# A change to a kernel

A Trainium2 kernel in raw Bass. Each change is traced through the code before it is run; then its result is given, and at the end why.

## The inputs

From the reference program:

~~~python
D_MODEL = 2048
BATCH = 1
SEQ = 256
DEPTH = 2
N_A = DEPTH // 2
N_B = DEPTH - N_A
A_QK_DIM = 128
A_V_DIM = 2 * A_QK_DIM
A_HEADS = D_MODEL // A_V_DIM
A_WIDTH = A_HEADS * A_V_DIM
B_HEAD_DIM = 128
B_HEADS = D_MODEL // B_HEAD_DIM
B_WIDTH = B_HEADS * B_HEAD_DIM
BLOCK = 128
NEG = -1e30
EPS = 1e-5
DN_ALPHA = (2.0 * DEPTH) ** 0.25
DN_BETA = (8.0 * DEPTH) ** -0.25
DEPTH_2 = 1
GRID_W = 64
CTX_LEN = 256
N_MIXERS = 2
S5_GROUP = 16
S5_GROUPS = D_MODEL // S5_GROUP
S5_STATE = 64
S5_DT_MIN = 0.001
S5_DT_MAX = 0.1
HG_HEADS = 16
HG_DK = D_MODEL // HG_HEADS
HG_DV = D_MODEL // HG_HEADS
HG_CHUNK = 32
MLP_HIDDEN = 4 * D_MODEL
NORM_EPS = 1e-6
_drawn_inputs = setup_inputs
def setup_inputs(seed=0):
    out = dict(first_inputs(seed))
    for name, value in second_inputs(seed + 1).items():
        if name != "x":
            out[name + "_2"] = value
    return out
def setup_inputs(seed=0):
    import zlib
    import numpy as np
    out = dict(_drawn_inputs(seed))
    spreads = {}
    factors = {'b_mod': 5.731,
     'a_lam_q1': 7.892,
     'a_lam_k1': 8.0,
     'a_lam_q2': 8.0,
     'a_lam_k2': 6.597,
     'a_subln_g': 25.873,
     'kv_b_mod': 8.0,
     'ctx_2': 83.456,
     'c_ctx_2': 158.848,
     'norm_mix_pre_2': 3.799,
     'norm_mix_post_2': 4.011,
     'norm_mlp_pre_2': 3.584,
     'norm_mlp_post_2': 4.133,
     's5_a_re_2': 200.0,
     's5_a_im_2': 3.732,
     's5_log_dt_2': 4.764,
     's5_b_re_2': 4.348,
     's5_b_im_2': 4.294,
     's5_c_re_2': 4.315,
     's5_c_im_2': 4.269}
    for name, (base, spread) in spreads.items():
        noise = np.random.default_rng([zlib.crc32(name.encode()), seed]).standard_normal(out[name].shape)
        drawn = base * np.exp(spread * noise) if base else spread * noise
        out[name] = __import__('jax').numpy.asarray(drawn.astype(out[name].dtype))
    for name, factor in factors.items():
        out[name] = (out[name] * factor).astype(out[name].dtype)
    return out
~~~

## The kernel

This version passes the check below. Parts that the changes do not touch are left out, as marked.

~~~python
import math
from contextlib import ExitStack
import concourse.bass as bass
from concourse import mybir
F32 = mybir.dt.float32
F32R = mybir.dt.float32r
ALU = mybir.AluOpType
ACT = mybir.ActivationFunctionType
AX = mybir.AxisListType.X
MUL, ADD, SUB, MAX, MIN = ALU.mult, ALU.add, ALU.subtract, ALU.max, ALU.min
D = 2048
KT = 16
# ... lines 13 to 19 left out
GA, GD, GC, GM, GV = (0, 1, 2), (0, 1, 2, 3), (5, 6), (4,), (0, 1, 2, 3, 5, 6)
GL, GT, GO = (0, 1), (2, 3), (2, 3, 5, 6)
class Turns:
    def __init__(self):
        self.at, self.turn, self.had = {}, {}, {}
    def use(self, key, group, dmas=1):
        k = self.turn.get(group, 0)
        self.turn[group] = k + 1
        place = group[k % len(group)]
        self.had[place] = self.had.get(place, 0) + dmas
        self.at[key] = (place, self.had[place])
class Order:
    def __init__(self, sems):
        self.sems, self.n, self.own = sems, {}, None
    def up(self, name):
        self.n[name] = self.n.get(name, 0) + 1
        self.own = (self.sems[name], self.n[name])
        return self.sems[name], 1
# ... lines 38 to 42 left out
MOD_END = {g: max(j for j, (h, _) in enumerate(MODS) if h == g) for g, _ in MODS}
MOD_FIRST = {g: min(j for j, (h, _) in enumerate(MODS) if h == g) for g, _ in MODS}
# ... lines 45 to 59 left out
FRONT = [(kind, 0, p) for kind in ("wout0", "q", "g", "k", "v", "wout1") for p in range(4)]
GLU = [(kind, 0, p) for p in range(4) for kind in ("value", "gate")]
MLP = [(kind, g, p) for g in range(4) for kind in ("in", "out") for p in range(4)]
STEPS = FRONT + GLU + MLP
# ... lines 64 to 69 stand in the diff
def tiles_by(part):
    return TILES_B + -(-(16 * N_PRE - TILES_B) * part // 96)
KK_AFTER = [min(16 * N_PRE, tiles_by(6 * (ch + 1)) + 2) for ch in range(16)]
def mod_done(group):
    return MOD_GROUPS.index(group) + 1
def tables():
    ring, bank = Turns(), Turns()
    slots = tuple(range(NSLOT))
    def load(*key):
        for q in range(4):
            ring.use((*key, q), slots)
    def mod(j):
        load("mod", j)
        bank.use(("mod", j), GM)
    def step(n):
        for q in range(4):
            if (n, q) in DVE_PART:
                ring.use(("mod", *DVE_PART[n, q]), slots)
            ring.use(("step", n, q), slots)
        for b in range(2):
            bank.use(("step", n, b), GD)
    def tile(i):
        pn, k = divmod(i, 16)
        if k == 0:
            for b in range(2):
                bank.use(("proj", pn, b), GD if pn < N_PRE else GL)
        if k % 4 == 0:
            ring.use(("proj", pn, k // 4), slots)
    for i in range(3):
        bank.use(("cols", i), GA)
# ... lines 100 to 144 left out
    for layer in range(2):
# ... lines 146 to 150 left out
        for n in (range(0, N_W1), range(N_W1, N_GLU))[layer]:
# ... lines 152 to 154 left out
            if n == N_K:
                bank.use(("zf",), GC)
# ... lines 157 to 164 left out
        for n in ("nFT", "FN"):
            bank.use((n,), GA)
        for t in range(35):
            if 0 <= t - 3 < 32:
                bank.use(("fo", t - 3), GC)
            if 0 <= t - 2 < 32:
                bank.use(("ft", t - 2), GT)
            if t < 32:
                bank.use(("fs", t), GL)
            if t in MOD_AT_B:
                mod(MOD_AT_B[t])
    bank.use(("ss", 1), GC)
    for pc in range(8):
        bank.use(("u", 1, pc), GC)
    for f in range(2):
        for i in range(8):
            ring.use(("ms", f, i), slots)
            bank.use(("vl", f, i), GV)
    for f in range(2):
        for i in range(4):
            for i2 in (i, i + 4):
                ring.use(("cl", f, i2), slots, 2)
            bank.use(("y", f, i), GD)
        for k in range(4 * f, 4 * f + 4):
# ... lines 189 to 197 stand in the diff
    return ring, bank
def build(nc, A, out):
    ctx = ExitStack()
    with ctx:
        ring_t, bank_t = tables()
        names = ["rows", "x", "ctx", "hc", "kk", "lam", "sub", "b", "c", "ar", "ai", "dt", "ms0", "ms1", "cl0", "cl1", "toep", "out", "bcg", "bcb",
                 "zf", "x_out", "x_back", "te0", "te1", "te2", "te3", "st0", "st1", "st2", "p0", "p1", "p2", "p3", "x1",
                 "dve", "act", "pool",
                 "ident", "cin", "cexp", "cact", "dtexp", "lam_cols", "scol", "mod_sum", "mod_bias", "Bbar", "taken", "half",
# ... lines 207 to 213 stand in the diff
        EMPTIED = [ctx.enter_context(nc.semaphore(f"bank{i}_emptied")) for i in range(7)]
        def landed(*key):
            i, n = ring_t.at[key]
            return LANDED[i], 16 * n
# ... lines 218 to 220 left out
        def emptied(*key):
            i, n = bank_t.at[key]
            return EMPTIED[i], n
        def fill(*key):
            return FILLED[bank_t.at[key][0]], 1
        def bank(*key):
            return banks[bank_t.at[key][0]]
        sb = lambda name, n: ctx.enter_context(nc.sbuf_tensor(name, [128, n], F32))
# ... lines 229 to 233 left out
        sm = sb("sm", 16 * 128)
        ident = sb("ident", 128)
# ... lines 236 to 238 left out
        st = sb("st", 256)
# ... lines 240 to 267 left out
        kk_d = nc.dram_tensor("corners", [128, 3840], F32).ap()
# ... lines 269 to 296 left out
        for name, src, n in vecs:
# ... lines 298 to 376 left out
        xv = tok2(0)
# ... lines 378 to 413 left out
        tz = sm[:, 1088:1120].rearrange("p (t h) -> p t h", t=2)
        zz = sm[:, 1120:1152].rearrange("p (t h) -> p t h", t=2)
        nFT = sm[:, 1408:1664]
        FN = sm[:, 1664:1696].rearrange("p (t h) -> p t h", t=2)
# ... lines 418 to 441 left out
        PHk, PLk, x_raw = DLk, HHk, kmaj(R3)
        PW, PG = HL[:, 1152:1152 + 512 * NT], WHI[:, 0:512 * NG]
        yN = y_mlp[:, :].rearrange("p (t n) -> p t n", t=2)
        aN = N1[:, :].rearrange("p (t n) -> p t n", t=2)
# ... lines 446 to 455 stand in the diff
            return [bank("step", n, b)[:, :] for b in range(2)]
        def whi(h):
            return (AW if h < 8 * N_GLU else WHI)[:, 1024 * (h % 4):1024 * (h % 4) + 1024].rearrange("p (k n) -> p k n", k=2)
        def raw_half(h):
# ... lines 460 to 478 left out
        part_no = {key: i + 1 for i, key in enumerate(part_of)}
        def spent(key):
            kind = key[0]
            if kind == "ms":
                return filled("vl", key[1], key[2])
            if kind == "cl":
                return filled("y", key[1], key[2] % 4)
            if kind == "step":
# ... lines 487 to 492 left out
        def sync_program(sp):
            order = list(ring_t.at)
            held = {}
            def place(*key):
                i = ring_t.at[key][0]
                if i in held:
                    sp.wait_ge(*spent(held[i]))
# ... lines 500 to 502 left out
            def load(key, W, k0, n0, q):
                dst, sem = place(*key, q)
                src = W[k0 + 512 * q:k0 + 512 * q + 512, n0:n0 + 512].rearrange("(k p) n -> p k n", p=128)
                sp.dma_start(dst.rearrange("p (k n) -> p k n", k=4), src).then_inc(sem, 16)
# ... lines 507 to 517 left out
            for dst, src in row_copies:
                sp.dma_start(dst, src).then_inc(S["rows"], 16)
# ... lines 520 to 531 left out
            sp.wait_ge(S["st0"], 16 * 6)
            sp.wait_ge(S["st1"], 16 * 5)
            sp.wait_ge(S["st2"], 16 * 5)
            sp.wait_ge(*filled("proj", 15, 1))
            sp.dma_start(reg(24576, 4096), proj_d[0]).then_inc(S["p0"], 16)
            sp.dma_start(reg(12288, 4096), proj_d[1]).then_inc(S["p1"], 16)
            sp.wait_ge(S["st0"], 16 * 8)
            sp.wait_ge(S["st1"], 16 * 8)
            sp.wait_ge(S["st2"], 16 * 8)
            sp.wait_ge(*filled("bl", 31, 1))
            sp.dma_start(reg(8192, 4096), proj_d[2]).then_inc(S["p2"], 16)
            sp.wait_ge(S["st0"], 16 * 11)
            sp.wait_ge(S["st1"], 16 * 11)
            sp.wait_ge(S["st2"], 16 * 10)
            sp.wait_ge(S["blm"], 32)
            sp.dma_start(reg(4096, 4096), proj_d[3]).then_inc(S["p3"], 16)
# ... lines 548 to 552 left out
            def step(n):
                kind, g, p = STEPS[n]
# ... lines 555 to 570 left out
            for n in range(N_W1, N_GLU):
                step(n)
                if n == N_W1:
                    sp.wait_ge(*filled("fo", 31))
                    sp.wait_ge(S["x_out"], 16)
                    sp.dma_start(reg(0, 4096), x_d).then_inc(S["x_back"], 16)
            sp.wait_ge(S["ms0"], 16 * 16)
            sp.wait_ge(S["ms1"], 16 * 16)
            def toep(f, i):
                e, g0 = toep_at(i), 8 * (8 * f + i)
                sp.dma_start(toep_rows(e), toep_d[:, 128 * g0:128 * g0 + 2048]).then_inc(S[f"te{e}"], 16)
            def cl(f, i):
                for i2 in (i, i + 4):
                    dst, sem = place("cl", f, i2)
                    c0 = 1024 * (8 * f + i2)
                    sp.dma_start(dst[:, 0:1024], cl_d[:, c0:c0 + 1024]).then_inc(sem, 16)
                    sp.dma_start(dst[:, 1024:2048], cl_d[:, 16384 + c0:16384 + c0 + 1024]).then_inc(sem, 16)
            sp.wait_ge(S["cl0"], 16 * 16)
            sp.wait_ge(S["cl1"], 16 * 16)
            sp.wait_ge(S["toep"], 16 * 64)
            sp.wait_ge(S["hc"], 16 * 8)
            for f in range(2):
                for i in range(8):
                    dst, sem = place("ms", f, i)
                    d0 = 64 * (i // 4) + 32 * f + 8 * (i % 4)
                    sp.dma_start(dst, m_state_d[:, d0 * 256:d0 * 256 + 2048]).then_inc(sem, 16)
# ... lines 597 to 601 left out
            sp.wait_ge(S["step"], 31)
# ... lines 603 to 605 left out
            sp.wait_ge(*filled("y", 0, 1))
# ... lines 607 to 610 left out
            sp.wait_ge(*filled("y", 0, 3))
            toep(1, 2)
            toep(1, 6)
            cl(1, 2)
            cl(1, 3)
# ... lines 616 to 625 stand in the diff
            def by_pair(dst, src, name):
                n = dst.shape[1] // 2
                for d_ in range(2):
                    for g2 in range(2):
                        g.dma_start(dst[64 * d_:64 * d_ + 64, n * g2:n * g2 + n],
                                    src[d_, 64 * g2:64 * g2 + 64]).then_inc(S[name], 16)
# ... lines 632 to 635 left out
            g.memset(ident[:, :], 0.0).then_inc(*o.up("pool"))
            g.wait_ge(*o.own)
            g.affine_select(out=ident[:, :], in_=ident[:, :], compare_op=ALU.not_equal, fill=1.0, base=0,
                            pattern=[[-1, 128]], channel_multiplier=1).then_inc(*o.up("ident"))
# ... lines 640 to 647 left out
            for r_, nm in enumerate(("re", "im")):
                by_pair(reg(R1 + 2048 * r_, 2048), A[f"s5_b_{nm}_2"][0].rearrange("d g p h -> d g (p h)"), "b")
            for r_, nm in enumerate(("re", "im")):
# ... lines 651 to 654 left out
            for i, n in enumerate(("a_lam_q1", "a_lam_k1", "a_lam_q2", "a_lam_k2")):
# ... lines 656 to 710 left out
            def norm_rows(l):
                g.dma_start(lnB, A["ln_b"][l:l + 1, :].to_broadcast([128, 2048])).then_inc(S["bcb"], 16)
                g.wait_ge(*filled("oT", l, 7))
                if l == 0:
                    g.dma_start(xv, A["x"][0].rearrange("(t p) n -> p t n", p=128)).then_inc(S["x1"], 16)
# ... lines 716 to 722 left out
            for q in range(8):
                g.wait_ge(*filled("step", N_Q + 4 + q, 1))
                for b in range(8):
                    dst = toep_d[16 * q:16 * q + 16].rearrange("h (a b x) -> b h a x", b=8, x=128)[b]
                    src = kk_d[16 * b:16 * b + 16].rearrange("h (a y) -> h a y", a=16)[:, :, 16 * (7 - q):16 * (7 - q) + 128]
                    g.dma_start(dst, src).then_inc(S["toep"], 16)
            g.wait_ge(*filled("fo", 31))
            norm_rows(1)
            for t2 in range(2):
                g.wait_ge(S["ln"], 3 + t2)
                for a_ in range(4):
                    p0 = 32 * a_ + 16 * t2
                    g.dma_start(HC[p0:p0 + 16], xv[:, t2, 512 * a_:512 * a_ + 512]).then_inc(S["hc"], 16)
        def scalar_program(a):
            o = Order(S)
            def act(dst, src, f, *to, **kw):
                return a.activation(dst, src, f, **kw).then_inc(*(to or o.up("act")))
            def copy(dst, src, *to):
                return a.copy(dst, src).then_inc(*(to or o.up("act")))
# ... lines 742 to 744 left out
            def own():
                a.wait_ge(*o.own)
            def rsqrt(dst, var, tmp, r):
                a.wait_ge(S["var"], r + 1)
                act(tmp, var, ACT.Ln)
                own()
                act(dst, tmp, ACT.Exp, *o.up("rs0"), scale=-0.5)
            def turned_in(which, dst, acol_, bcol_, n_scol):
                for k2 in range(1, 8, 2):
                    a.wait_ge(*filled("xt", which, k2))
                    if k2 == 1:
                        a.wait_ge(S["scol"], n_scol)
                    for j in range(2):
                        k = 2 * k2 + j
                        act(dst[:, k, :], bank("xt", which, k2)[:, 256 * j:256 * j + 256], ACT.Identity,
                            *(empty("xt", which, k2) if j else o.up("act")), scale=acol_[:, k:k + 1], bias=bcol_[:, k:k + 1])
                    yield k2
            def bcast(which, dst, *part):
                for q in part or range(4):
                    a.wait_ge(*filled("bc", which, q))
                    copy(dst[:, 512 * q:512 * q + 512], bank("bc", which, q)[:, :], *empty("bc", which, q))
            def to_T(layer):
                for k2 in range(8):
                    a.wait_ge(*filled("oT", layer, k2))
                    if layer == 0:
                        a.wait_ge(S["on"], min(2 * k2 + 2, 8))
                    copy(AHk[:, 2 * k2:2 * k2 + 2, :], bank("oT", layer, k2)[:, :].rearrange("p (j n) -> p j n", j=2), *o.up("oth"))
            def in_hi(dst, src, q):
                copy(quarter(dst, q), quarter(src, q), *o.up("hhi"))
            def w_hi(h):
                if h >= 8 * NS:
# ... lines 776 to 781 left out
            def round_of(n, last=False):
                for h in range(8 * n + 4, 8 * n + (8 if last else 12)):
                    if h == 8 * n + 11:
                        finish(n)
# ... lines 786 to 791 stand in the diff
                bs_ = step_banks(n)
                if kind == "q":
                    for j, b in enumerate(bs_):
                        k = 4 * p + 2 * j
                        a.wait_ge(*filled("step", n, j))
                        a.mul(qT[1][:, k:k + 2, :], b.rearrange("p (j n) -> p j n", j=2), QK_SCALE).then_inc(*empty("step", n, j))
                elif kind == "g":
                    for j, b in enumerate(bs_):
# ... lines 800 to 803 left out
                elif kind == "k":
                    for j, b in enumerate(bs_):
# ... lines 806 to 808 left out
                elif kind == "v":
                    if p == 0:
                        a.wait_ge(S["x_out"], 16)
                    for j, b in enumerate(bs_):
                        a.wait_ge(*filled("step", n, j))
                        copy(vN[1][:, j, cs], b, *empty("step", n, j))
                elif kind == "value":
                    for j, b in enumerate(bs_):
                        a.wait_ge(*filled("step", n, j))
                        if n == N_GLU and j == 0:
                            a.wait_ge(S["hlo"], 4 * OPERAND[N_GLU] + 4)
                        copy(aN[:, j, cs], b, *empty("step", n, j))
                elif kind == "gate":
                    for j, b in enumerate(bs_):
                        a.wait_ge(*filled("step", n, j))
                        if p:
                            a.wait_ge(S["gated"], 2 * p - 1 + j)
                        act(exs[j], b, ACT.Sigmoid, *empty("step", n, j))
                elif kind == "out" and gr == 0:
# ... lines 828 to 833 stand in the diff
                        a.wait_ge(*filled("step", n, j))
                        if i:
                            a.wait_ge(S["hid"], i + j - 1)
                        act(SQ[:, 512 * j:512 * j + 512], b, ACT.Relu, *empty("step", n, j))
# ... lines 838 to 855 left out
            def split_in(which, raw_, acol_, bcol_, n_scol, dst, first=8 * NS):
                for k2 in turned_in(which, raw_, acol_, bcol_, n_scol):
                    if k2 > 1:
                        a.wait_ge(*emptied("xt", which, k2 - 3))
                        own()
                        in_hi(dst, raw_, k2 // 2 - 1)
                        w_hi(first + k2 // 2 - 1)
                a.wait_ge(*emptied("xt", which, 6))
# ... lines 864 to 915 left out
            def turn(run):
                a.wait_ge(S["rstd"], run + 1)
                for q in range(1, 8, 2):
                    src, dst = row_of(run, q)
# ... lines 920 to 968 left out
            for t in range(21):
                if 0 <= t - 5 < 16:
# ... lines 971 to 976 left out
                    act(MSB[:, 1792:2048], b[:, 0:256], ACT.Square, *empty("ao", i), scale=r0,
                        accum_out=ssq_a[:, 2 * h + t2:2 * h + t2 + 1])
                if 0 <= t - 1 < 16:
# ... lines 980 to 982 left out
                    for c in range(2):
                        act(p[:, c, :], p[:, c, :], ACT.Exp, *o.up("aexp" if c else "act"), bias=s_[:, c:c + 1],
                            accum_out=s_[:, 2 + c:3 + c])
# ... lines 986 to 1039 left out
            def v_step(f, i):
                d_, sl, hf = i // 4, i // 2 % 2, i % 2
# ... lines 1042 to 1061 left out
            def squares(p):
                for j in range(2):
                    a.wait_ge(S["gated"], 2 * p + j + 1)
                    own()
                    act(SQ[:, 0:512], aN[:, j, 512 * p:512 * p + 512], ACT.Square, *o.up("gsq"),
                        accum_out=ssq_g[:, 4 * j + p:4 * j + p + 1])
            a.wait_ge(*filled("z", 7))
            a.wait_ge(S["step"], 62)
            for h in range(8 * N_GLU, 8 * N_GLU + 4):
                w_hi(h)
            for t in range(6):
# ... lines 1073 to 1078 left out
                    in_hi(HHk, zT, q)
                if t < 4:
                    if t == 0:
                        a.wait_ge(*emptied("z", 6))
                    own()
# ... lines 1084 to 1113 stand in the diff
                return v.tensor_tensor(dst, x, y, op).then_inc(*(to or o.up("dve")))
            def ts(dst, x, s1, s2, o1, o2, *to):
                if s2 is None:
                    return v.tensor_scalar(dst, x, s1, None, o1).then_inc(*(to or o.up("dve")))
                return v.tensor_scalar(dst, x, s1, s2, o1, o2).then_inc(*(to or o.up("dve")))
            def stt(dst, x, s1, y, o1, o2, *to):
                return v.scalar_tensor_tensor(out=dst, in0=x, scalar=s1, in1=y, op0=o1, op1=o2
                                              ).then_inc(*(to or o.up("dve")))
            def copy(dst, src, *to):
                return v.tensor_copy(dst, src).then_inc(*(to or o.up("dve")))
            def recip(dst, src, *to):
                return v.reciprocal(dst, src).then_inc(*(to or o.up("dve")))
# ... lines 1126 to 1128 left out
            def own():
                v.wait_ge(*o.own)
            def newton(dst, var, tmp, r, *to):
                v.wait_ge(S["rs0"], r + 1)
                tt(tmp, dst, dst, MUL)
                own()
                tt(tmp, tmp, var, MUL)
                own()
                ts(tmp, tmp, -0.5, 1.5, MUL, ADD)
                own()
                tt(dst, dst, tmp, MUL, *to)
            def turned_in(which, dst, acol_, bcol_):
                for k2 in range(0, 8, 2):
                    v.wait_ge(*filled("xt", which, k2))
                    if k2 == 0:
# ... lines 1144 to 1148 left out
                    yield k2
            def to_T(layer, *part):
                for k2 in part or range(8):
                    v.wait_ge(S["oth"], 8 * layer + k2 + 1)
                    tt(ALk[:, 2 * k2:2 * k2 + 2, :], bank("oT", layer, k2)[:, :].rearrange("p (j n) -> p j n", j=2),
                       AHk[:, 2 * k2:2 * k2 + 2, :], SUB, *empty("oT", layer, k2))
            def w_lo(h):
                if h >= 8 * NS:
# ... lines 1157 to 1159 left out
            def in_lo(dst, hi_, src, q, n):
                v.wait_ge(S["hhi"], 4 * OPERAND[n] + q + 1)
                own()
                tt(quarter(dst, q), quarter(src, q), quarter(hi_, q), SUB, *o.up("hlo"))
            def split_in(which, raw_, acol_, bcol_, hi_, dst, n, first=8 * NS):
                for k2 in turned_in(which, raw_, acol_, bcol_):
                    if k2:
                        v.wait_ge(*emptied("xt", which, k2 - 1))
                        in_lo(dst, hi_, raw_, k2 // 2 - 1, n)
                        w_lo(first + k2 // 2 - 1)
                v.wait_ge(*emptied("xt", which, 7))
                in_lo(dst, hi_, raw_, 3, n)
                w_lo(first + 3)
            def round_of(n, last=False):
                for h in range(8 * n + 4, 8 * n + (8 if last else 12)):
                    if h == 8 * n + 11:
                        finish(n)
                    w_lo(h)
                    if n < 8 and h % 2:
                        scan_ctx(1)
                    if n - n % 2 in DVE_MOD.values():
# ... lines 1181 to 1186 stand in the diff
                c_k, w_k = cwide[:, k, mod_c(j)], chunk("mod", j, k // 4)[:, k % 4, :]
                if k == 0 and j - 2 in DVE_MOD:
                    v.wait_ge(S["mod_sum"], j - 1)
                if k % 4 == 0:
                    v.wait_ge(*landed("mod", j, k // 4))
                own()
                to = o.up("dtaken" if k % 4 == 3 else "dve")
                if k == 0:
                    ts(mod_acc(j), w_k, c_k, None, MUL, None, *to)
                else:
                    stt(mod_acc(j), w_k, c_k, mod_acc(j), MUL, ADD, *to)
            def finish(n):
                kind, gr, p = STEPS[n]
                cs = slice(512 * p, 512 * p + 512)
                bs_ = step_banks(n)
                if kind in ("wout0", "wout1"):
                    for j, b in enumerate(bs_):
                        v.wait_ge(*filled("step", n, j))
                        own()
                        tt(res_tmp, b, bcA[:, cs], MUL, *empty("step", n, j))
                        own()
                        stt(xv[:, j, cs], xv[:, j, cs], ALPHA, res_tmp, MUL, ADD)
                        own()
                        v.bn_stats(bs[:, j, p, :], xv[:, j, cs]).then_inc(*o.up("dve"))
                elif kind == "g":
                    for j, b in enumerate(bs_):
                        v.wait_ge(S["gsil"], 2 * p + j + 1)
                        tt(gN[1][:, j, cs], b, exb[j], MUL, *empty("step", n, j))
                elif kind == "gate":
                    for j in range(2):
# ... lines 1217 to 1222 stand in the diff
                        if gr == 1:
# ... lines 1224 to 1229 stand in the diff
                        sq = SQ[:, 512 * j:512 * j + 512]
                        v.wait_ge(*emptied("step", n, j))
                        tt(sq, sq, sq, MUL, *o.up("relu2"))
                    for j in range(2):
# ... lines 1234 to 1436 left out
            v.wait_ge(S["ident"], 1)
            v.tensor_reduce(mask16[:, 0:16], ident[:, :].rearrange("p (b h) -> p h b", b=8), AX, ADD).then_inc(*o.up("dve"))
# ... lines 1439 to 1441 left out
            def cmul(xr, xi, Lv, nd, T, d0, outr, outi, tmp, neg, name):
                o4 = lambda y: y.rearrange("p (d t h) -> p d t h", d=nd, t=T)
                X = lambda x: x[:, d0:d0 + nd, :].unsqueeze(2).to_broadcast([128, nd, T, 16])
# ... lines 1445 to 1489 left out
            v.reduce_sum(ls[:, 0:1], lamv[:, 0:128], AX).then_inc(*o.up("dve"))
            v.reduce_sum(ls[:, 1:2], lamv[:, 256:384], AX).then_inc(*o.up("lamx"))
# ... lines 1492 to 1511 left out
            def turn(run):
                v.wait_ge(S["rstd"], run + 1)
                for q in range(0, 8, 2):
                    src, dst = row_of(run, q)
# ... lines 1516 to 1588 left out
            for t in range(21):
# ... lines 1590 to 1606 left out
                if 0 <= t - 1 < 16:
# ... lines 1608 to 1621 left out
                    v.tensor_reduce(s_[:, 0:2], p, AX, MAX, negate=True).then_inc(*o.up("amax"))
# ... lines 1623 to 1638 left out
            def layer_norm(l):
# ... lines 1640 to 1648 left out
                for t2 in range(2):
                    for op, sc_, row in ((SUB, mv[:, t2, 0:1], lnG), (MUL, st[:, 6 + t2:7 + t2], lnB)):
                        own()
                        for hf in range(2):
                            cs = slice(1024 * hf, 1024 * hf + 1024)
# ... lines 1654 to 1656 left out
            v.wait_ge(*emptied("bc", "m0g", 3))
            for n in range(N_W1):
# ... lines 1659 to 1666 left out
                elif n == N_K:
                    v.wait_ge(*emptied("xt", "q", 7))
# ... lines 1669 to 1693 left out
            for t in range(35):
                if 0 <= t - 3 < 32:
# ... lines 1696 to 1698 left out
                    cs = slice(128 * h, 128 * h + 128)
# ... lines 1700 to 1704 left out
                if 0 <= t - 1 < 32:
# ... lines 1706 to 1715 left out
                    v.tensor_reduce(s_[:, 0:1], p, AX, MAX, negate=True).then_inc(*o.up("fmax"))
# ... lines 1717 to 1719 left out
            v.tensor_reduce(of_row, ident[:, :].rearrange("p (c q) -> p q c", q=8), AX, ADD).then_inc(*o.up("dve"))
            v.memset(sm[:, 1168:1424], 0.0).then_inc(*o.up("dve"))
# ... lines 1722 to 1726 left out
            v.wait_ge(*emptied("bc", "m1g", 3))
# ... lines 1728 to 1731 left out
            v.memset(ones, 1.0).then_inc(*o.up("ones"))
# ... lines 1733 to 1762 left out
            for h in range(8 * N_GLU, 8 * N_GLU + 4):
                w_lo(h)
            for t in range(6):
                if 0 <= t - 2 < 4:
# ... lines 1767 to 1771 left out
                    in_lo(HLk, HHk, zT, q, N_GLU)
                if t < 4:
                    z, e_ = reg(4096 + 1024 * t, 1024), reg(8192 + 1024 * t, 1024)
                    v.wait_ge(S["gq"], t + 1)
                    ts(e_, e_, 0.044715, 1.0, MUL, ADD)
                    own()
                    tt(e_, e_, z, MUL, *o.up("gx"))
            mod_bias("m2b")
            own()
# ... lines 1781 to 1813 stand in the diff
                if n == max(DVE_MOD.values()) + 3:
# ... lines 1815 to 1829 stand in the diff
            def tr(dst, src, k=128):
                return p.transpose(dst, src, ident[0:k, 0:k])
            said = {}
            def room(*key):
                i = bank_t.at[key][0]
                if i in said:
                    p.wait_ge(*emptied(*said[i]))
                said[i] = key
            def sums(j):
                group, nt = MODS[j]
                if j in DVE_MOD:
                    p.wait_ge(S["dtaken"], 4 * list(DVE_MOD).index(j) + 4)
                    p.wait_ge(S["ones"], 1)
# ... lines 1843 to 1848 left out
                for i in range(4):
                    c0 = 256 + 2 * (nt + i) if group == "m2a" else mod_base(j) + i
                    rows, by = (mod_acc(j), ones) if j in DVE_MOD else (ROWS, sel[:, c_])
                    t = mm(MB0[:, c0:c0 + c_.stop - c_.start], rows[:, 128 * i:128 * i + 128], by, True, True)
                t.then_inc(S["mod_sum"], 1)
            def mod(j):
                if j and j - 1 not in [MOD_END[g_] for g_ in SUMMED]:
                    sums(j - 1)
                for q in range(4):
                    w = chunk("mod", j, q)
                    p.wait_ge(*landed("mod", j, q))
                    if q == 0:
                        room("mod", j)
# ... lines 1862 to 1867 stand in the diff
                    room(*key)
                    for j in range(2):
                        for t2 in range(2):
                            k = 2 * k2 + j
                            t = tr(bank(*key)[:, 256 * j + 128 * t2:256 * j + 128 * t2 + 128],
                                   src[:, t2, 128 * k:128 * k + 128])
                    t.then_inc(*fill(*key))
            def to_T(layer, *part):
                for k2 in part or range(8):
                    key = ("oT", layer, k2)
                    if layer == 0:
                        p.wait_ge(S["on"], k2 + 1)
                    room(*key)
                    for j in range(2):
                        for t2 in range(2):
                            k = 2 * k2 + j
                            t = tr(bank(*key)[:, 256 * j + 128 * t2:256 * j + 128 * t2 + 128],
                                   oN[layer][:, t2, 128 * k:128 * k + 128])
                    t.then_inc(*fill(*key))
            def bcast(which, colap, *part):
                for q in part or range(4):
                    room("bc", which, q)
                    for j in range(4):
                        k = 4 * q + j
                        t = mm(bank("bc", which, q)[:, 128 * j:128 * j + 128],
                               colap[:, k:k + 1].to_broadcast([128, 128]), ident[:, :], True, True)
                    t.then_inc(*fill("bc", which, q))
            def multiply(n):
                kind, gr, pn = STEPS[n]
                a_hi, a_lo = (AHk, ALk) if n < N_GLU else (DHk, DLk) if kind == "out" else (HHk, HLk)
                for j in range(2):
                    room("step", n, j)
                for r in range(8):
# ... lines 1901 to 1904 left out
                    if kind == "out" and r % 2 == 0:
                        p.wait_ge(S["hid"], 8 * gr + r + 2)
# ... lines 1907 to 1913 left out
                    if kind in TURNED:
                        for cb in range(4):
# ... lines 1916 to 1921 left out
                            if r == 7 and cb % 2:
                                t.then_inc(*fill("step", n, cb // 2))
                    else:
                        for j in range(2):
# ... lines 1926 to 1930 left out
                            if r == 7:
                                t.then_inc(*fill("step", n, j))
                    if r < 7:
                        t.then_inc(S["half"], 1)
            def pre_tile(i):
# ... lines 1936 to 1943 left out
                for b in range(2):
# ... lines 1945 to 1954 left out
                    if k == 15:
                        t.then_inc(*fill("proj", pn, b))
                if k < 15:
                    t.then_inc(S["tile"], 1)
            p.wait_ge(S["ident"], 1)
            p.wait_ge(S["rows"], 16 * len(row_copies))
            for i in range(3):
                m = min(128, ncol - 128 * i)
                room("cols", i)
                tr(bank("cols", i)[:, 0:m], reg(128 * i, 128)[0:m, :], k=m).then_inc(*fill("cols", i))
            p.wait_ge(S["cact"], 2)
            for j in range(8):
# ... lines 1967 to 1970 left out
                if j == 4:
# ... lines 1972 to 1975 left out
                    t.then_inc(*fill("lam"))
            sums(MOD_END["m0s"])
            turn_in(0, x0, range(6, 8))
            def state(i):
# ... lines 1980 to 1983 left out
                for j in range(4):
                    h = 4 * h4 + j
                    for g2 in range(2):
                        src = craw[:, r_, g2, h, :] if i >= 8 else braw[:, r_, g2, :, h]
                        t = mm(bank("st", w, i % 8)[64 * g2:64 * g2 + 64, 128 * j:128 * j + 128], src, ident[:, :], True, True)
                t.then_inc(*fill("st", w, i % 8))
            def corners(ch):
# ... lines 1991 to 2000 left out
                t.then_inc(*fill("kk", ch))
# ... lines 2002 to 2012 left out
            def u_turn(run, pc):
# ... lines 2014 to 2022 left out
                t.then_inc(*fill("u", run, pc))
            def u_sums(run):
                room("ss", run)
                if run == 0:
                    p.wait_ge(S["sq"], 1)
                    p.wait_ge(S["sq_even"], 1)
                    mm(bank("ss", 0)[:, 0:8], sel[:, :], ssu, True, True).then_inc(*fill("ss", 0))
                else:
# ... lines 2031 to 2034 left out
                    t.then_inc(*fill("ss", 1))
# ... lines 2036 to 2040 left out
            t.then_inc(*fill("fu"))
# ... lines 2042 to 2048 left out
            def v_chunk(key, mv, Uv, d0):
# ... lines 2050 to 2058 left out
                t.then_inc(*fill(*key))
            for b in range(33):
                if b < 32:
                    p.wait_ge(S["blm"], b + 1)
                    for r in range(2):
# ... lines 2064 to 2066 left out
                        t.then_inc(*fill("bl", b, r))
# ... lines 2068 to 2078 left out
            for t_ in range(21):
                if 0 <= t_ - 5 < 16:
# ... lines 2081 to 2089 left out
                    t.then_inc(*fill("ao", i))
                if 0 <= t_ - 4 < 16:
# ... lines 2092 to 2096 left out
                    t.then_inc(*fill("at", i))
                if t_ < 16:
# ... lines 2099 to 2104 left out
                    t.then_inc(*fill("as", t_))
# ... lines 2106 to 2109 left out
            for n in range(N_W1):
# ... lines 2111 to 2115 left out
                elif n == N_K:
                    turn_in("k", xv)
                    p.wait_ge(S["zf"], 32)
                    p.wait_ge(*emptied("xt", "k", 6))
                    p.wait_ge(*emptied("xt", "k", 7))
# ... lines 2121 to 2125 left out
                    t.then_inc(*fill("zf"))
# ... lines 2127 to 2133 left out
            t.then_inc(*fill("nFT"))
# ... lines 2135 to 2138 left out
            t.then_inc(*fill("FN"))
            p.wait_ge(*emptied("FN"))
            for t_ in range(35):
                if 0 <= t_ - 3 < 32:
# ... lines 2143 to 2149 left out
                    t.then_inc(*fill("fo", i))
                if 0 <= t_ - 2 < 32:
# ... lines 2152 to 2156 left out
                    t.then_inc(*fill("ft", i))
                if t_ < 32:
# ... lines 2159 to 2165 left out
                    mm(b[:, 0:w_], ident[0:16, h:h + 1].to_broadcast([16, 128]), nFT[0:16, 0:w_], False, True
                       ).then_inc(*fill("fs", t_))
# ... lines 2168 to 2184 left out
            for f in range(2):
                p.wait_ge(S["step"], 31 * (f + 1))
                for i in range(4):
# ... lines 2188 to 2197 left out
                    room("y", f, i)
                    for j in range(4):
                        out_ = [b[32 * n:32 * n + 32, 128 * j:128 * j + 128] for n in range(4)]
                        for d_ in range(2):
                            for r_ in range(2):
                                for n, (i2, g2) in enumerate(four):
                                    h2 = slice(64 * g2, 64 * g2 + 64)
                                    s_ = Hs[h2, f, 32 * d_:32 * d_ + 32, r_, 4 * i2 + j]
                                    mm(out_[n], s_, cl[i2][h2, d_, j, r_, :], d_ == 0 and r_ == 0, False)
                        for n, (i2, g2) in enumerate(four):
                            t = mm(out_[n], UL[:, 32 * f + 4 * i2 + j + 64 * g2, :], wt[i2][:, 2 * (4 * g4 + j) + g2, :], False, True)
                    t.then_inc(*fill("y", f, i))
                for i in (2, 3):
                    p.wait_ge(*emptied("y", f, i))
                for k in range(4 * f, 4 * f + 4):
                    room("z", k)
                    for q in range(4):
                        t = tr(bank("z", k)[:, 128 * q:128 * q + 128], Y[:, k // 2, 4 * (k % 2) + q, :, :].rearrange("p g h -> p (g h)"))
                    t.then_inc(*fill("z", k))
            for n in range(N_GLU, N_MLP):
# ... lines 2218 to 2234 stand in the diff
        @block.sync
        def _(e):
            sync_program(e)
        @block.gpsimd
# ... lines 2239 to 2254 left out
def kernel(**inputs):
# ... lines 2256 to 2260 left out
    for name in _INS:
        a = _np.ascontiguousarray(inputs[name])
        arrays[f"in_{name}"] = a
        args[name] = nc.dram_tensor(f"in_{name}", a.shape, mybir.dt.from_np(a.dtype), kind="ExternalInput").ap()
    out = nc.dram_tensor("out_0", (1, 256, 2048), F32, kind="ExternalOutput").ap()
# ... lines 2266 to 2268 left out
~~~

## The check

Each version is built for the chip and then run in the instruction-level simulator with its race detector on. The run must end, and the outputs must be finite and agree with the reference within bounds. A version can fail by a data race, a semaphore race, a deadlock, NaN or inf, wrong values, a read of memory that it has not written, or a refusal by the build. The simulator fills memory that was never written with NaN and refuses most reads of bytes that still belong to an earlier tile. The race detector takes semaphore waits and drains, with what follows from them, as order. Queue order serves between TensorE's matmuls and transposes, except in the row-tile case below; on another engine it does not order a compute instruction's write after an earlier compute instruction's read, whatever the distance. It also counts as data races, when nothing orders them, two engines on one PSUM bank and 32-partition quadrant, reads included; two matmuls from different row tiles of one tiling mode into one bank and quadrant; and two Pool instructions in which different Q7 cores both read or both write the same 16 partitions, the cores being counted from each operand's start partition. A wait on an engine's compute instruction covers its earlier compute instructions. Most reads of SBUF or PSUM bytes last written under another tensor's name are refused, padding included.

## Change 1, to the kernel above

~~~diff
--- before.py
+++ after.py
@@ -64,6 +64,7 @@
 N_Q, N_K, N_W1, N_GLU, N_MLP, NS = 4, 12, 20, len(FRONT), len(FRONT) + len(GLU), len(STEPS)
 DVE_MOD = {48 + i: n for i, n in enumerate((24, 26, 28, 30, 40, 42, 44, 46))}
 DVE_PART = {(n + (c + 1) // 2, 2 - c % 2 * 2): (j, c) for j, n in DVE_MOD.items() for c in range(4)}
+ROW_AT = {N_GLU: "mix", NS - 6: "mlp"}
 TURNED = ("q", "k", "in")
 TURNS_AT = ((0, 1, 2), (3,), (4, 5), (6,), (7,), (), (), ())
 OPERAND = {"pre": 0, N_Q: 1, N_K: 2, N_GLU: 3, N_MLP: 4}
@@ -189,9 +190,9 @@
             bank.use(("z", k), GD)
     for n in range(N_GLU, NS):
         step(n)
-        if n in (N_GLU + 2, NS - 3):
+        if n in ROW_AT:
             for q in range(4):
-                bank.use(("bc", "mlp" if n == NS - 3 else "mix", q), GC)
+                bank.use(("bc", ROW_AT[n], q), GC)
         if n == N_MLP - 1:
             for k in range(8):
                 bank.use(("xt", "mlp", k), GA)
@@ -207,7 +208,7 @@
                  "tile", "thi", "tlo", "gsig", "bd", "clm", "mask", "lamx", "lame", "acol", "sq", "sq_even", "var", "rs0", "rstd", "u_made", "fu", "ss_rows", "turn_v", "turn_a", "blm",
                  "amax", "aexp", "amix", "on", "res", "ln", "gsil", "zt", "zl", "lf", "fmax", "fexp", "step",
                  "gq", "gx", "gs", "gz", "oth", "hhi", "hlo", "whi", "wlo", "gated", "gsq", "relu2", "hidhi", "hid",
-                 "pcol", "xn", "xres", "xsq", "ones", "dtaken", "dmod"]
+                 "pcol", "xn", "xres", "xsq", "ysq", "ones", "dtaken", "dmod"]
         S = {n: ctx.enter_context(nc.semaphore(n)) for n in names}
         LANDED = [ctx.enter_context(nc.semaphore(f"ring{i}_landed")) for i in range(NSLOT)]
         FILLED = [ctx.enter_context(nc.semaphore(f"bank{i}_filled")) for i in range(7)]
@@ -446,10 +447,12 @@
         SQ = sm[:, 0:1024]
         exs = [sm[:, 1024 + 512 * j_:1536 + 512 * j_] for j_ in range(2)]
         ones = st[:, 250:251]
-        ssq_g = st[:, 128:136]
+        ssq_g, ssq_x = st[:, 128:136], st[:, 8:12]
+        diag = [sm[:, 1024 + 128 * t2:1152 + 128 * t2] for t2 in range(2)]
         pcol, pcol2 = st[:, 64:80], st[:, 80:96]
         row_mix, row_mlp = reg(20480, 2048), N1[:, 0:2048]
         junk_mix, junk_mlp = reg(22528, 2048), N1[:, 2048:4096]
+        row_halves = [(t2, slice(1024 * hf, 1024 * hf + 1024)) for t2 in range(2) for hf in range(2)]
         def quarter(a, q):
             return a[:, 4 * q:4 * q + 4, :]
         def step_banks(n):
@@ -616,10 +619,10 @@
             for n in range(N_GLU, NS):
                 step(n)
             out_v = out[0].rearrange("(t p) n -> p t n", p=128)
-            for t2 in range(2):
-                sp.wait_ge(S["xres"], 3 + t2)
-                sp.dma_start(out_v[:, t2, :], xv[:, t2, :]).then_inc(S["out"], 16)
-            sp.wait_ge(S["out"], 32)
+            for i, (t2, cs) in enumerate(row_halves):
+                sp.wait_ge(S["xres"], 5 + i)
+                sp.dma_start(out_v[:, t2, cs], xv[:, t2, cs]).then_inc(S["out"], 16)
+            sp.wait_ge(S["out"], 16 * 4)
             assert not order
         def gpsimd_program(g):
             o = Order(S)
@@ -786,6 +789,12 @@
                     w_hi(h)
                 if last:
                     finish(n)
+            def mlp_squares(p):
+                for j in range(2):
+                    a.wait_ge(*emptied("step", NS - 4 + p, j))
+                    own()
+                    act(junk_mlp[:, 0:512], yN[:, j, 512 * p:512 * p + 512], ACT.Square, *o.up("ysq"),
+                        accum_out=ssq_g[:, 4 * j + p:4 * j + p + 1])
             def finish(n):
                 kind, gr, p = STEPS[n]
                 cs = slice(512 * p, 512 * p + 512)
@@ -828,6 +837,8 @@
                     for j, b in enumerate(bs_):
                         a.wait_ge(*filled("step", n, j))
                         copy(yN[:, j, cs], b, *empty("step", n, j))
+                elif kind == "out" and gr == 3 and p:
+                    mlp_squares(p - 1)
                 elif kind == "in":
                     i = 2 * (4 * gr + p)
                     for j, b in enumerate(bs_):
@@ -1084,30 +1095,28 @@
                     act(reg(8192 + 1024 * t, 1024), reg(4096 + 1024 * t, 1024), ACT.Square, *o.up("gq"))
             for n in range(N_GLU, N_MLP):
                 round_of(n)
-                if n == N_GLU + 2:
+                if n in ROW_AT:
                     bcast("mix", row_mix)
                 if n % 2 == 0 and n > N_GLU:
                     squares((n - N_GLU) // 2 - 1)
             a.preload_act_table_set(logs)
             squares(3)
             rsqrt(st[:, 0:2], st[:, 2:4], st[:, 4:6], 5)
-            for t2 in range(2):
-                a.wait_ge(S["xres"], t2 + 1)
-                own()
-                act(junk_mix, xv[:, t2, :], ACT.Square, *o.up("xsq"), accum_out=st[:, 2 + t2:3 + t2])
-            rsqrt(st[:, 0:1], st[:, 2:3], st[:, 4:5], 6)
+            for i, (t2, cs) in enumerate(row_halves):
+                a.wait_ge(S["xres"], i + 1)
+                own()
+                act(junk_mix[:, cs], xv[:, t2, cs], ACT.Square, *o.up("xsq"), accum_out=ssq_x[:, i:i + 1])
+                if i == 2:
+                    rsqrt(st[:, 0:1], st[:, 2:3], st[:, 4:5], 6)
             rsqrt(st[:, 1:2], st[:, 3:4], st[:, 5:6], 7)
-            a.wait_ge(S["xn"], 1)
+            a.wait_ge(S["xn"], 2)
             split_in("mlp", raw, pcol, M("m2", 48), 4, HHk)
             for n in range(N_MLP, NS):
                 round_of(n)
-                if n == NS - 3:
+                if n in ROW_AT:
                     bcast("mlp", row_mlp)
-            for t2 in range(2):
-                a.wait_ge(*emptied("step", NS - 1, 1))
-                own()
-                act(junk_mlp, yN[:, t2, :], ACT.Square, *o.up("xsq"), accum_out=st[:, 2 + t2:3 + t2])
-                rsqrt(st[:, t2:t2 + 1], st[:, 2 + t2:3 + t2], st[:, 4 + t2:5 + t2], 8 + t2)
+            mlp_squares(3)
+            rsqrt(st[:, 0:2], st[:, 2:4], st[:, 4:6], 8)
         def vector_program(v):
             o = Order(S)
             def tt(dst, x, y, op, *to):
@@ -1181,6 +1190,12 @@
                         mod_piece(n, h - 8 * n - 4)
                 if last:
                     finish(n)
+            def by_row(dst, p, row, squared, spread_, js=range(2)):
+                cs = slice(512 * p, 512 * p + 512)
+                v.wait_ge(*emptied("bc", spread_, 3))
+                for j in js:
+                    v.wait_ge(S[squared], 2 * p + j + 1)
+                    tt(dst[:, j, cs], dst[:, j, cs], row[:, cs], MUL)
             def mod_piece(n, s):
                 j = next(j_ for j_, n_ in DVE_MOD.items() if n_ == n - n % 2)
                 k = 8 * (n % 2) + s
@@ -1217,6 +1232,8 @@
                         v.wait_ge(*emptied("step", n, j))
                         own()
                         tt(aN[:, j, cs], aN[:, j, cs], exs[j], MUL, *o.up("gated"))
+                    if p:
+                        by_row(aN, p - 1, row_mix, "gsq", "mix")
                 elif kind == "out" and gr:
                     for j, b in enumerate(bs_):
                         v.wait_ge(*filled("step", n, j))
@@ -1224,6 +1241,8 @@
                             v.wait_ge(*emptied("step", n - 8, j))
                         own()
                         tt(yN[:, j, cs], b, yN[:, j, cs], ADD, *empty("step", n, j))
+                    if gr == 3 and p:
+                        by_row(yN, p - 1, row_mlp, "ysq", "mlp")
                 elif kind == "in":
                     i = 2 * (4 * gr + p)
                     for j in range(2):
@@ -1781,33 +1800,38 @@
             tt(pcol, M("m2", 32), C("npost"), MUL, *o.up("pcol"))
             for n in range(N_GLU, N_MLP):
                 round_of(n)
-            def add_gated(src, tmp_, t2):
-                for hf in range(2):
-                    cs = slice(1024 * hf, 1024 * hf + 1024)
-                    stt(tmp_[:, t2, cs], src[:, t2, cs], st[:, t2:t2 + 1], row[:, cs], MUL, MUL)
-                own()
-                for hf in range(2):
-                    cs = slice(1024 * hf, 1024 * hf + 1024)
-                    tt(xv[:, t2, cs], xv[:, t2, cs], tmp_[:, t2, cs], ADD, *o.up("xres" if hf else "dve"))
-            v.wait_ge(S["gsq"], 8)
-            v.reduce_sum(st[:, 2:4], ssq_g.rearrange("p (t n) -> p t n", t=2), AX).then_inc(*o.up("dve"))
-            own()
-            ts(st[:, 2:4], st[:, 2:4], 1.0 / D, 1e-6, MUL, ADD, *o.up("var"))
-            newton(st[:, 0:2], st[:, 2:4], st[:, 4:6], 5)
-            v.wait_ge(*emptied("bc", "mix", 3))
-            row = row_mix
-            own()
-            add_gated(aN, yN, 0)
-            add_gated(aN, yN, 1)
-            for t2 in range(2):
-                v.wait_ge(S["xsq"], t2 + 1)
-                ts(st[:, 2 + t2:3 + t2], st[:, 2 + t2:3 + t2], 1.0 / D, 1e-6, MUL, ADD, *o.up("var"))
-                newton(st[:, t2:t2 + 1], st[:, 2 + t2:3 + t2], st[:, 4 + t2:5 + t2], 6 + t2)
-                own()
-                ts(yN[:, t2, :], xv[:, t2, :], st[:, t2:t2 + 1], None, MUL, None, *o.up("xn" if t2 else "dve"))
+            def row_factors(dst, row, squared, spread_, r):
+                by_row(dst, 3, row, squared, spread_, (0,))
+                v.wait_ge(S[squared], 8)
+                v.reduce_sum(st[:, 2:4], ssq_g.rearrange("p (t n) -> p t n", t=2), AX).then_inc(*o.up("dve"))
+                own()
+                ts(st[:, 2:4], st[:, 2:4], 1.0 / D, 1e-6, MUL, ADD, *o.up("var"))
+                by_row(dst, 3, row, squared, spread_, (1,))
+                newton(st[:, 0:2], st[:, 2:4], st[:, 4:6], r)
+                own()
+            def add_scaled(src, i):
+                t2, cs = row_halves[i]
+                stt(xv[:, t2, cs], src[:, t2, cs], st[:, t2:t2 + 1], xv[:, t2, cs], MUL, ADD, *o.up("xres"))
+            def x_factor(t2):
+                newton(st[:, 12 + t2:13 + t2], st[:, 2 + t2:3 + t2], st[:, 4 + t2:5 + t2], 6 + t2)
+                own()
+                ts(diag[t2], ident[:, :], st[:, 12 + t2:13 + t2], None, MUL, None, *o.up("xn"))
+            def x_var(t2):
+                v.wait_ge(S["xsq"], 2 * t2 + 2)
+                ts(st[:, 2 + t2:3 + t2], ssq_x[:, 2 * t2:2 * t2 + 1], ssq_x[:, 2 * t2 + 1:2 * t2 + 2], 1.0 / D, ADD, MUL)
+                own()
+                ts(st[:, 2 + t2:3 + t2], st[:, 2 + t2:3 + t2], 1e-6, None, ADD, None, *o.up("var"))
+            row_factors(aN, row_mix, "gsq", "mix", 5)
+            for i in range(3):
+                add_scaled(aN, i)
+            x_var(0)
+            add_scaled(aN, 3)
+            x_factor(0)
             mod_bias("m2d")
             own()
             stt(pcol, M("m2", 64), 1.0, C("mpre"), ADD, MUL, *o.up("scol"))
+            x_var(1)
+            x_factor(1)
             split_in("mlp", raw, pcol, M("m2", 48), HHk, HLk, N_MLP)
             for n in range(N_MLP, NS):
                 round_of(n)
@@ -1815,15 +1839,9 @@
                     mod_bias("m2c")
                     own()
                     tt(pcol2, M("m2", 80), C("mpost"), MUL, *o.up("pcol"))
-            row = row_mlp
-            for t2 in range(2):
-                v.wait_ge(S["xsq"], 3 + t2)
-                ts(st[:, 2 + t2:3 + t2], st[:, 2 + t2:3 + t2], 1.0 / D, 1e-6, MUL, ADD, *o.up("var"))
-                newton(st[:, t2:t2 + 1], st[:, 2 + t2:3 + t2], st[:, 4 + t2:5 + t2], 8 + t2)
-            v.wait_ge(*emptied("bc", "mlp", 3))
-            own()
-            add_gated(yN, yN, 0)
-            add_gated(yN, yN, 1)
+            row_factors(yN, row_mlp, "ysq", "mlp", 8)
+            for i in range(4):
+                add_scaled(yN, i)
         def tensor_program(p):
             def mm(dst, l_, r_, start, stop):
                 return p.matmul(dst, l_, r_, start=start, stop=stop, skip_group_check=True)
@@ -1862,6 +1880,18 @@
                     for i in range(4):
                         t = mm(bank("mod", j)[32 * i:32 * i + 32, :], cwide[:, 4 * q + i, :], w[:, i, :], q == 0, q == 3)
                     t.then_inc(*(fill("mod", j) if q == 3 else (S["taken"], 1)))
+            def turn_scaled():
+                for k2 in range(8):
+                    key = ("xt", "mlp", k2)
+                    room(*key)
+                    for t2 in range(2):
+                        if k2 == 0:
+                            p.wait_ge(S["xn"], t2 + 1)
+                        for j in range(2):
+                            k = 2 * k2 + j
+                            t = mm(bank(*key)[:, 256 * j + 128 * t2:256 * j + 128 * t2 + 128], xv[:, t2, 128 * k:128 * k + 128],
+                                   diag[t2], True, True)
+                    t.then_inc(*fill(*key))
             def turn_in(which, src, part=range(8)):
                 for k2 in part:
                     key = ("xt", which, k2)
@@ -2218,17 +2248,16 @@
                 multiply(n)
                 if n - 2 in DVE_MOD.values():
                     sums(48 + (n - 2 - N_GLU) // 2)
-                if n == N_GLU + 2:
+                if n in ROW_AT:
                     p.wait_ge(S["pcol"], 1)
                     bcast("mix", pcol)
             sums(MOD_END["m2d"])
-            p.wait_ge(S["xn"], 1)
-            turn_in("mlp", yN)
+            turn_scaled()
             for n in range(N_MLP, NS):
                 multiply(n)
                 if n > N_MLP + 2 and n - 2 in DVE_MOD.values():
                     sums(next(j for j, n_ in DVE_MOD.items() if n_ == n - 2))
-                if n == NS - 3:
+                if n in ROW_AT:
                     p.wait_ge(S["pcol"], 2)
                     bcast("mlp", pcol2)
         block = ctx.enter_context(nc.Block())
~~~

### Trace

1. The diff in order.
 - `ROW_AT` maps N_GLU and NS-6 to row spreads; the bank table follows, with `bc` keys in GC.
 - Semaphore `ysq` is added; `ssq_x` = st 8:12; `diag` = sm 1024:1280; `row_halves` lists four halves.
 - Sync stores four halves on `xres` 5 to 8 and waits `out` 64.
 - Scalar: `mlp_squares`, the moved bcasts, four x squares, rsqrts numbered 6, 7, 8.
 - Vector: `by_row` in finish(gate) and in finish(out, gr 3); `row_factors`, `add_scaled`, `x_factor`, `x_var`.
 - Tensor: `turn_scaled` replaces `turn_in("mlp", yN)`; bcasts move.

2. Constants. FRONT has 24 steps, GLU 8 and MLP 32, so N_GLU = 24, N_MLP = 32, NS = 64. ROW_AT is {24: "mix", 58: "mlp"}. The table adds `bc` after step 24 and step 58; Tensor calls `room("bc", ...)` after multiply(24) and multiply(58). Table and program agree. The `sums` write `MB0`, not a GC bank.

3. Could the earlier bcast stall? At n=24 Tensor waits `pcol` 1, which Vector raises before round_of(24). At n=58 it waits 2, and Vector raises that in the block at n == 46+3 = 49. Scalar drains the banks after its rounds 24 and 58. Vector first waits `emptied("bc","mix",3)` in finish(25), p=0? No: `if p` makes it finish(27). For mlp it is finish(61). Both come after the Scalar copies, so no cycle shows.

4. Does row_mix at round 24, or row_mlp at 58, overwrite live bytes? Scalar's copy waits on a Tensor fill issued after multiply(24), and a wait on an engine's compute instruction covers its earlier compute instructions, so Tensor's earlier reads are ordered. row_mlp sits in N1, where aN was last read by the adds before N_MLP. The full map of `reg` and `mod_acc` is left out; no printed user conflicts.

5. Gated rows. finish(27) on Vector calls by_row(aN, 0), which waits `gsq` 1 and 2. Scalar runs squares(0) after round_of(26), waiting `gated` 1 and 2 from finish(25). Middle: finish(29) waits 3, 4 from squares(1) after round 28. Last: finish(31) waits 5, 6 from squares(2) after round 30. by_row 3 waits 7, 8 from squares(3). The multiply in place follows the square that reads the same chunk. For the MLP, finish(61) waits `ysq` 1 and 2; Scalar issues mlp_squares(0) in its own finish(61), waiting for the emptied counts of step 60, which Vector raises in finish(60). The last, mlp_squares(3), waits for step 63. No loop of waits.

6. ssq_g is reused: 4*j+p by Scalar in finish(61). The mix reduce_sum read it long before, ordered through `var`. junk_mlp is rewritten by Scalar with own() each time. These close.

7. Counts. `xres` gets four from mix and four from mlp; sync waits 5..8. `xsq` gets four; x_var waits 2 then 4. `var` goes to 6 from row_factors r=5, then 7, 8 from x_var, and 9 from the mlp row_factors; rsqrt(…, 8) waits `rstd`-independent `var` 9. `rs0` likewise reaches 9. `xn` reaches 2, which Scalar and Tensor wait. All match.

8. Order of the x squares. Scalar i=0..2 wait `xres` 1..3, and at i=2 rsqrt 6 waits `var` 7. Vector does adds 0..2, x_var(0) on `xsq` 2, then add 3. Scalar can meet `var` 7 before Vector needs `xsq` 4. No deadlock. rsqrt 6 writes st 0 after `var` 7, whose instruction follows an own() that covers adds 0 and 1. rsqrt 7 writes st 1 after `var` 8, following own() after add 3. No race.

9. diag. Vector's last exs read is finish(31); row_factors' own() waits cover it before x_factor writes sm 1024:1280. Tensor waits `xn` 1, 2. The product is xv.T @ diag: token block transposed, columns scaled by the factor, [128,128] into disjoint quarters of one bank. The operands are SBUF fp32 and the output PSUM, which the Trainium skill's page on the TensorEngine allows. `diag` columns come from ident times a [P,1] scalar: legal. xv adds are covered by the own() in newton before `xn`.

10. Who writes the start value of x_factor's Newton step? x_factor calls `newton(st[:, 12 + t2:13 + t2], st[:, 2 + t2:3 + t2], st[:, 4 + t2:5 + t2], 6 + t2)`. newton first runs `tt(tmp, dst, dst, MUL)` and ends with `tt(dst, dst, tmp, MUL)`, so dst must already hold the approximate rsqrt. Scalar for r=6 writes `rsqrt(st[:, 0:1], ...)` and for r=7 `rsqrt(st[:, 1:2], ...)`: columns 0 and 1. In rsqrt, `act(dst, tmp, ACT.Exp, ...)` writes only dst. ssq_x ends at column 11, so accum_out does not reach 12 or 13 either. No printed line puts the estimate in columns 12 and 13. The `rs0` wait is met, yet the value lies elsewhere.

11. What do columns 12 and 13 hold? For row_factors the dst is st 0:2 on both engines, so that pair is sound. For x, Newton computes y(1.5 - 0.5 v y²) with y stale. One step repairs a good estimate, not an unrelated one. Other uses of `st` are in omitted lines: the bn_stats buffer `bs` (2 × 4 × 6 = 48 columns), for one, has no visible address. If an earlier phase wrote these columns, the read is finite and wrong; if not, it is a read of memory that was never written.

12. Does a wrong factor reach the output? diag scales the transposed x; split_in then adds `M("m2", 48)` as bias, so the later norm does not cancel the scale relative to the shift. The MLP branch, re-normalised, changes direction and is added to xv. Both tokens' halves take this path.

13. Weighing. The mismatch of step 10 is certain on every schedule; no race or deadlock was found ahead of it. The kind turns on whether st 12:14 was written before. The st buffer is small and shared by many statistics in the earlier phases, so stale finite values are the likelier content, and wrong values the forecast; a never-written read is the alternative.

Verdict before the run: it gives wrong values (chance of passing: 4 in 100).

### Result

The version read memory that it had not written, or went out of bounds.

~~~text
RuntimeError: Attempt to read data for sbuf tensor st (id: 13) accessed memory that's uninitialized
~~~

## Trying a fix

Step 10 found it: the message names `st`, and `newton` in `x_factor` starts from columns 12 and 13, while Scalar's `rsqrt` 6 and 7 write columns 0 and 1. The run settles step 11's open question as never written. Scalar's two destinations must become 12 and 13, matching Vector and keeping the branch factors intact.

~~~diff
--- before.py
+++ after.py
@@ -1108,6 +1108,6 @@
                 act(junk_mix[:, cs], xv[:, t2, cs], ACT.Square, *o.up("xsq"), accum_out=ssq_x[:, i:i + 1])
                 if i == 2:
-                    rsqrt(st[:, 0:1], st[:, 2:3], st[:, 4:5], 6)
-            rsqrt(st[:, 1:2], st[:, 3:4], st[:, 5:6], 7)
+                    rsqrt(st[:, 12:13], st[:, 2:3], st[:, 4:5], 6)
+            rsqrt(st[:, 13:14], st[:, 3:4], st[:, 5:6], 7)
             a.wait_ge(S["xn"], 2)
             split_in("mlp", raw, pcol, M("m2", 48), 4, HHk)
~~~

Each estimate now lies where `newton` reads it, and the waits on `rs0` 7 and 8 order the write before the read. No semaphore count changes. Columns 12 and 13 lie past `ssq_x`, and columns 0 and 1 stay untouched until `rsqrt` 8, which follows `var` 9. The remaining risk is a fault hidden behind the first: the earlier spread of `row_mix`, `row_mlp` or `junk_mlp` may meet bytes used by left-out lines. Chance of passing: 80 in 100.

The patched version passed the check.

The pass confirms the seed's new place and, together with it, the rest of the change in the simulator; no run was made on a chip. The patch cures the fault: `newton` now refines the estimate it waits for. It adds no wait and gives up no part of the change. The `row_mix`, `row_mlp` and `junk_mlp` risk in the forecast was a guess at left-out lines, and the check found no fault there. No other printed place needs mending.

## Why change 1 failed

The rule comes from the check: a version can fail by a read of memory that it has not written, as Vector's read of `st` does here. A wait on a count orders the seed's write before the read, but does not show that both name the same bytes. Before the change, Scalar and Vector named the same columns for the x factors.

A chip would be harmed too (not run). By the code, the step computes y(1.5 - 0.5 v y²) from whatever bytes remain, and the result scales `diag` and hence the MLP input.

The trace in hindsight. Step 10 found the cause exactly. The error lies in step 13, which turned it into a forecast of wrong values. Step 13 says "stale finite values are the likelier content" because `st` is shared by many statistics. That was assumed without a writer.

Apart from `x_factor` itself, the printed uses of `st` are specific: 0 to 5 for factors, variances and temporaries, `st[:, 6 + t2:7 + t2]` in the layer norm, `st[:, 8:12]`, `st[:, 64:80]`, `st[:, 80:96]`, `st[:, 128:136]` and `st[:, 250:251]`. None covers 12 or 13. Step 11 rightly left both outcomes open and noted that `bs` has no visible address, so it gave step 13 no ground to prefer old data.

The check asks who wrote the bytes before the first read. With no writer shown, an unwritten read was the forecast that the evidence carried, ahead of wrong values. The wait counts of step 7 recount correctly, and they hold in the patched version too: `var` reaches 6, 7, 8 and 9.

To carry over. When a change moves a value that one engine seeds and another refines in place, check that both name the same columns, since a matching semaphore count does not show it. If no line writes the columns read before the read, the check refuses most such reads, a Vector read like the one here among them. Where lines are left out, an older write stays possible, but it should not be taken as the likelier case without a sign of one.
